# A change to a kernel

A Trainium2 kernel in Tile. Each change is traced through the code before it is run; then its result is given, and at the end why.

## The inputs

From the reference program:

~~~python
D_MODEL = 1024
BATCH = 1
SEQ = 512
DEPTH = 2
HEAD_DIM = 64
A_HEADS = 6
A_PATTERNS = ((128, 1), (512, 4), (2048, 16))
B_HEADS = 5
B_QK_DIM = 32
B_V_DIM = 64
C_HEADS = 5
C_Q_RANK = 192
C_KV_RANK = 128
C_NOPE_DIM = 64
C_ROPE_DIM = 32
C_V_DIM = 64
C_ROPE_THETA = 10000.0
ROPE_THETA = 500000.0
ROPE_FRACTION = 4
IN_COLS = (A_HEADS * HEAD_DIM, A_HEADS * HEAD_DIM, A_HEADS * HEAD_DIM,
           B_HEADS * 2 * B_QK_DIM, B_HEADS * 2 * B_QK_DIM, B_HEADS * B_V_DIM,
           C_Q_RANK, C_KV_RANK, C_ROPE_DIM)
IN_WIDTH = sum(IN_COLS)
MIX_WIDTH = A_HEADS * HEAD_DIM + B_HEADS * B_V_DIM + C_HEADS * C_V_DIM
N_EXPERTS = 16
CAPACITY_FACTOR = 2
EXPERT_FF = 1408
Q_BLOCK = 128
NORM_EPS = 1e-6
SUBLN_EPS = 1e-5
NEG_INF = -1e30
kernel_name = 'hybrid_dilated_diff_mla_ec_encoder'
_drawn_inputs = setup_inputs
def setup_inputs(seed: int = 0) -> dict:
    key = jax.random.key(seed)
    ks = jax.random.split(key, 24)
    f32 = jnp.float32
    def nrm(k, shape, fan_in):
        return jax.random.normal(k, shape, f32) * (fan_in ** -0.5)
    def gain(k, shape):
        return 1.0 + 0.02 * jax.random.normal(k, shape, f32)
    x = jax.random.normal(ks[0], (BATCH, SEQ, D_MODEL), f32)
    offsets = jax.random.randint(ks[1], (BATCH, 1), 0, 1024)
    positions = (jnp.arange(SEQ, dtype=jnp.int32)[None, :] + offsets).astype(jnp.int32)
    return {
        'x': x,
        'positions': positions,
        'attn_norm_g': gain(ks[2], (DEPTH, D_MODEL)),
        'w_in': nrm(ks[3], (DEPTH, D_MODEL, IN_WIDTH), D_MODEL),
        'lam_q1': 0.1 * jax.random.normal(ks[4], (DEPTH, B_QK_DIM), f32),
        'lam_k1': 0.1 * jax.random.normal(ks[5], (DEPTH, B_QK_DIM), f32),
        'lam_q2': 0.1 * jax.random.normal(ks[6], (DEPTH, B_QK_DIM), f32),
        'lam_k2': 0.1 * jax.random.normal(ks[7], (DEPTH, B_QK_DIM), f32),
        'diff_subln_g': gain(ks[8], (DEPTH, B_V_DIM)),
        'mla_q_norm_g': gain(ks[9], (DEPTH, C_Q_RANK)),
        'mla_w_uq': nrm(ks[10], (DEPTH, C_Q_RANK, C_HEADS * (C_NOPE_DIM + C_ROPE_DIM)), C_Q_RANK),
        'mla_kv_norm_g': gain(ks[11], (DEPTH, C_KV_RANK)),
        'mla_w_ukv': nrm(ks[12], (DEPTH, C_KV_RANK, C_HEADS * (C_NOPE_DIM + C_V_DIM)), C_KV_RANK),
        'dil_out_g': gain(ks[13], (DEPTH, A_HEADS * HEAD_DIM)),
        'mla_out_g': gain(ks[14], (DEPTH, C_HEADS * C_V_DIM)),
        'w_out': nrm(ks[15], (DEPTH, MIX_WIDTH, D_MODEL), MIX_WIDTH),
        'ffn_norm_g': gain(ks[16], (DEPTH, D_MODEL)),
        'w_router': nrm(ks[17], (DEPTH, D_MODEL, N_EXPERTS), D_MODEL),
        'w_gate': nrm(ks[18], (DEPTH, N_EXPERTS, D_MODEL, EXPERT_FF), D_MODEL),
        'w_up': nrm(ks[19], (DEPTH, N_EXPERTS, D_MODEL, EXPERT_FF), D_MODEL),
        'w_down': nrm(ks[20], (DEPTH, N_EXPERTS, EXPERT_FF, D_MODEL), EXPERT_FF),
        'final_norm_g': gain(ks[21], (D_MODEL,)),
    }
def setup_inputs(seed=0):
    import zlib
    import numpy as np
    out = dict(_drawn_inputs(seed))
    spreads = {}
    factors = {'lam_q1': 2.934,
     'lam_q2': 7.34,
     'lam_k2': 3.576,
     'diff_subln_g': 4.299,
     'mla_q_norm_g': 4.434,
     'mla_kv_norm_g': 2.698,
     'dil_out_g': 3.372,
     'mla_out_g': 3.927,
     'ffn_norm_g': 3.528,
     'final_norm_g': 2.776}
    for name, (base, spread) in spreads.items():
        noise = np.random.default_rng([zlib.crc32(name.encode()), seed]).standard_normal(out[name].shape)
        drawn = base * np.exp(spread * noise) if base else spread * noise
        out[name] = __import__('jax').numpy.asarray(drawn.astype(out[name].dtype))
    for name, factor in factors.items():
        out[name] = (out[name] * factor).astype(out[name].dtype)
    return out
~~~

## The kernel

This version passes the check below. Parts that the changes do not touch are left out, as marked.

~~~python
import math
from contextlib import ExitStack
import numpy as np
import concourse.bass as bass
import concourse.tile as tile
from concourse import mybir
from concourse.masks import make_identity
from concourse._compat import with_exitstack
F32 = mybir.dt.float32
F32R = mybir.dt.float32r
BF16 = mybir.dt.bfloat16
I32 = mybir.dt.int32
U32 = mybir.dt.uint32
AF = mybir.ActivationFunctionType
ALU = mybir.AluOpType
AX = mybir.AxisListType
PSUM = bass.MemoryType.PSUM
DRAM = bass.MemoryType.DRAM
P = 128
S = 512
D = 1024
L = 2
NT = S // P
KD = D // P
E = 16
FF = 1408
NJ = FF // P
CAP = 64
SLOT = 3072
RING = 3
SEQ = [0, 1, 4, 's0', 2, 3, 's2', 5, 6, 7, 9, 8, 'hx', 10, 11, 's1']
PAD = 168
AFTER = [[2, 3, 5, 8], [1, 5, 7, 10], [2, 3, 6, 9]]
H_ON = 'vvvvavaa'
L_ON = 'ppvvvvvv'
W_AT = [56, 59, 63, 65, 65, 66, 67, 68]
FILL = {65: 3, 66: 3, 67: 6, 68: 6, 69: 6, 70: 3, 71: 1, 72: 3, 73: 3, 74: 3, 75: 3, 76: 3, 62: 1}
SPLIT_IN = [2, 3, 2, 3] + [0, 2, 3] * 3 + [0] + [2, 3] * 4
LAG = 5
ON_DVE = [4, 9, 36, 45, 54]
OC_ON = 'aaaaaaaa'
HQ_ON = 'aaaap'
WHEN = [[(1, 0), (2, 6), (3, 2), (3, 2), (6, 0), (8, 6), (9, 2)], [(1, 0), (2, 6), (3, 2), (4, 2), (6, 2), (7, 6), (8, 4)]]
EVAC = (0, 1)
EXPS = (1, 3)
MIX = (1, 6)
TURN = 3
VALUES = (2, 6)
PREP = [-3, 8, 8, 0, 6]
PLAN = [(0, 1), (1, 1), (2, 2), (3, 2), (4, 2), (0, 0), (1, 2), (5, 2)]
PART_ON = 'vvav'
# ... lines 52 to 57 stand in the diff
FIRST_MARKS = 0
SCATTER_AT = (2, 4)
HALVED = 8
EASE = 5
RES = {}
DIRECT = (3,)
WARM_0 = ()
WARM_A = (256,)
WARM_C = (512, 512)
WARM_P = (512,)
WARM_B = {4: 512, 6: 256}
BOTH = 'aaaaaaaa2222222323333333'
def order_out():
    work = []
    for k in range(KD):
        work += [(t, k, "a") for t in range(3)] + [(0, k, "b"), (0, k, "c")]
        if k == KD - 2:
            work += [(1, q, part) for q in range(KD - 1) for part in "bc"]
    work += [(1, KD - 1, "b"), (1, KD - 1, "c")]
    ks = {"2": [4, 5, 2, 3, 0, 1, 6, 7], "3": [4, 5, 2, 3, 0, 1, 6, 7], "a": [4, 5, 6, 7, 0, 1, 2, 3]}
    for c in BOTH:
        k = ks[c].pop(0)
        work += [(3, k, "a")] if c == "a" else [(int(c), k, "b"), (int(c), k, "c")]
    n = len(work) - HALVED
    return [(*w, (0, 1)) for w in work[:n]] + [(*w, (h,)) for h in range(2) for w in work[n:]]
XT_ACT = ((3, 0), (3, 1))
GROUPS = ((0, 1), (2,), (3,))
PB = 9
RB = 24
SA = 64 ** -0.5
SB = 32 ** -0.5
SC = 96 ** -0.5
BIG = 1.0e30
TWO_PI = 6.283185
INV_A = [1.0, 0.193922758102417, 0.03760603070259094, 0.00729266507551074, 0.001414213445968926,
         0.00027424818836152554, 5.3182957344688475e-05, 1.0313385246263351e-05]
INV_B = [1.0, 0.03760603070259094, 0.001414213445968926, 5.3182957344688475e-05]
INV_C = [1.0, 0.5623413324356079, 0.3162277638912201, 0.17782793939113617, 0.10000000149011612,
         0.05623412877321243, 0.03162277862429619, 0.017782794311642647, 0.009999999776482582,
         0.005623413249850273, 0.003162277862429619, 0.0017782794311642647, 0.0010000000474974513,
         0.000562341301701963, 0.0003162277862429619, 0.00017782794020604342]
SHUF_A = [i ^ 8 if i < 16 else i for i in range(32)]
SHUF_B = [i ^ 4 if i < 8 else i for i in range(32)]
SHUF_C = [i ^ 16 for i in range(32)]
PG_Q, PG_KV, PG_MIX, PG_LAM, PG_WR, PG_FFN, PG_N = 0, 2, 3, 11, 139, 267, 283
CN_INV, CN_MIXS, CN_MIXE, CN_BS, CN_REST, CN_TOK, CN_N = 0, 1, 17, 81, 86, 89, 93
ORDER = [6, 11, 7, 12, 8, 13, 9, 14, 10, 15, 0, 1, 2, 3, 4, 5]
def twelve_bits(v, n):
    out, rest = [], v
    for _ in range(n):
        m, e = math.frexp(rest)
        piece = math.ldexp(math.floor(m * 4096.0), e - 12)
        out.append(piece)
        rest -= piece
    return out
@with_exitstack
def body(ctx, tc, x_in, pos, w_in, w_uq, w_ukv, w_out, w_gate, w_up, w_down, gatt, gfin, params, consts, band, sel, out):
    nc = tc.nc
    cp = ctx.enter_context(tc.tile_pool(name="cp", bufs=1))
    ring = ctx.enter_context(tc.tile_pool(name="ring", bufs=1, reuse_waits="tile"))
    pp = ctx.enter_context(tc.tile_pool(name="pp", bufs=8, space=PSUM))
    dp = ctx.enter_context(tc.tile_pool(name="dp", bufs=1, space=DRAM))
    uid = [0]
    def nm(s):
        uid[0] += 1
        return f"{s}_{uid[0]}"
    def bank():
        return pp.tile([P, 512], F32, tag="ps", name=nm("ps"))
    state = {"extra": None}
    def slot(tag):
        return ring.tile([P, SLOT], F32, tag=tag, name=nm("slot"))
    def load(src):
        v = state["extra"]()
        tc.keep_in_program_order(nc.sync.dma_start(v, src))
        return v[:, :FF], v[:, FF:]
    cn = cp.tile([P, CN_N], F32, name="cn")
    x = cp.tile([P, NT, D], F32, name="x")
    gcol = cp.tile([P, L, KD], F32, name="gcol")
    nc.sync.dma_start(gcol, gatt)
    mhalf = cp.tile([P, 8], F32, name="mhalf")
    nc.vector.memset(mhalf, -0.5)
    ident = cp.tile([P, P], F32, name="ident")
    make_identity(nc, ident)
# ... lines 141 to 146 left out
    xrow_d = [dp.tile([S, D], F32, name=f"xrow_d{l}") for l in range(L)]
# ... lines 148 to 151 left out
    def row_rstd(pool, ss, n, eps):
        v = pool.tile([P, 8], F32, tag="rr", bufs=RB, name=nm("v"))[:, :1]
        nc.vector.tensor_scalar(v, ss, 1.0 / n, eps, op0=ALU.mult, op1=ALU.add)
        return power(pool, v, 1)
    def make_angles(pool):
        iota_i = pool.tile([P, S], I32, tag="P", bufs=PB, name="iota_i")[:, :P]
# ... lines 158 to 161 left out
        w = [pool.tile([P, S], F32, tag="P", bufs=PB, name=f"tabw{i}").rearrange("p (a b) -> p a b", a=4) for i in range(2)]
        pi, ni = w[0][:, 0].bitcast(I32), w[0][:, 1].bitcast(I32)
# ... lines 164 to 177 left out
        def steps():
            yield tc.keep_in_program_order(V.tensor_copy(ang, pi))
            yield V.tensor_scalar(ang, ang, cn[:, CN_INV : CN_INV + 1], None, op0=ALU.mult)
            yield V.tensor_scalar(ah, ang, 4097.0, None, op0=ALU.mult)
# ... lines 182 to 184 left out
            yield V.tensor_scalar(f, ah, c[0], None, op0=ALU.mult)
            yield from frac(f)
            for part, piece in ((al, c[0]), (ah, c[1])):
                yield V.tensor_scalar(u, part, piece, None, op0=ALU.mult)
                yield from frac(u)
                yield V.tensor_add(f, f, u)
            yield V.tensor_scalar(ah, ah, c[2], None, op0=ALU.mult)
            yield V.scalar_tensor_tensor(ah, al, c[1], ah, op0=ALU.mult, op1=ALU.add)
# ... lines 193 to 196 left out
            yield V.tensor_scalar(f, f, 0.25, None, op0=ALU.add)
            yield from wrap(f)
        def sines():
            got = []
            for src, tag in ((f, "w0"), (u, "w1")):
                wide = pool.tile([P, S], F32, tag=tag, name=f"wide_{tag}")
                nc.gpsimd.memset(wide, 0.0)
                for t in range(NT):
                    q = slice(32 * t, 32 * t + 32)
                    nc.scalar.activation(wide[q, t * P : (t + 1) * P], src[q], AF.Sin, scale=TWO_PI)
# ... lines 207 to 209 left out
    def make_tables(tabs, sl, cs, sn):
        for i in range(6):
# ... lines 212 to 214 left out
            if i % 2 == 0:
                nc.vector.tensor_scalar(tabs[i][q], pt[q], cn[q, CN_REST + i // 2 : CN_REST + i // 2 + 1], None, op0=ALU.add)
# ... lines 217 to 219 left out
    def attention(l, ap, wk, op):
        lam_init = 0.8 - 0.6 * math.exp(-0.3 * l)
        tab_c = ap.tile([P, 2, S], F32, name="tab_c")
        pg = ap.tile([P, PG_N], F32, name="pg")
# ... lines 224 to 234 left out
        for tag, bufs, size in (("P", PB, S), ("st", 4, 4 * S), ("lq", 3, 8), ("lp", 4, 8), ("pad", 1, PAD), *((f"pt{i}", 1, 4 * S) for i in range(4)), ("rr", RB, 8), ("w0", 2, S), ("w1", 2, S), ("w2", 2, S), ("w3", 2, S), ("a", 2, E)):
            for _ in range(bufs):
                wk.tile([P, size], F32, tag=tag, bufs=bufs, name=nm("lay"))
        rb = wk.tile([P, S], F32, tag="P", bufs=PB, name="rb")
# ... lines 239 to 256 left out
        def fetch():
            if len(loaded) < len(plan):
                c0, n, _ = plan[len(loaded)]
                v = slot(f"s{(len(loaded) + 2) % RING}")[:, : KD * n].rearrange("p (k f) -> p k f", k=KD)
                cuts = (0, 128, n) if not loaded else (0, n)
                for a, b in zip(cuts, cuts[1:]):
                    tc.keep_in_program_order(nc.sync.dma_start(v[:, :, a:b], w_in[l, :, c0 + a : c0 + b].rearrange("(k p) f -> p k f", p=P)))
                    if l == 0 and not loaded and a == 0:
                        for t in range(NT):
                            tc.keep_in_program_order(nc.sync.dma_start(x[:, t, :], x_in[t * P : (t + 1) * P, :]))
# ... lines 267 to 271 left out
        nc.sync.dma_start(pg, params[l])
# ... lines 273 to 278 left out
        def split(i):
# ... lines 280 to 285 left out
            for a, m in cols:
                src = loaded[gi][:, ks[0] : ks[-1] + 1, a : a + m]
                nc.scalar.copy(w[:, 0, :, o : o + m], src)
                nc.vector.tensor_tensor(w[:, 1, :, o : o + m], src, w[:, 0, :, o : o + m].bitcast(F32), op=ALU.subtract)
                o += m
            return w, o
        def turn_x(t):
            for h in range(2):
                pt = bank()
                for k in range(4):
                    nc.tensor.transpose(pt[:, k * P : (k + 1) * P], x[:, t, (h * 4 + k) * P : (h * 4 + k + 1) * P], ident)
                gx = wk.tile([P, S], F32, tag="P", bufs=PB, name=nm("gx")).rearrange("p (k s) -> p k s", k=4)
                g = gcol[:, l, h * 4 : h * 4 + 4].unsqueeze(2).to_broadcast([P, 4, P])
                hv = xh[:, h * 4 : h * 4 + 4, t * P : (t + 1) * P]
                nc.vector.tensor_tensor(gx, pt.rearrange("p (k s) -> p k s", k=4), g, op=ALU.mult)
                nc.scalar.copy(hv, gx)
                nc.vector.tensor_tensor(xl[h][:, :, t * P : (t + 1) * P], gx, hv.bitcast(F32), op=ALU.subtract)
        def row_norms():
            ss = wk.tile([P, 8], F32, tag="rr", bufs=RB, name=nm("ss"))[:, :NT]
            for t in range(NT):
                junk = wk.tile([P, D], F32, tag="pt1", bufs=1, name=nm("junk"))
                op_ = nc.scalar.activation(junk, x[:, t, :], AF.Square, accum_out=ss[:, t : t + 1])
                tc.keep_in_program_order(op_)
            v = wk.tile([P, 8], F32, tag="rr", bufs=RB, name=nm("v"))[:, :NT]
            nc.vector.tensor_scalar(v, ss, 1.0 / D, 1e-6, op0=ALU.mult, op1=ALU.add)
            return power(wk, v, NT)
        def spread(r):
            b = bank()
            for t in range(NT):
                nc.tensor.transpose(b[:, t * P : (t + 1) * P], r[:, t : t + 1].to_broadcast([P, P]), ident)
            nc.scalar.copy(rb, b)
        def heat(n):
            if n:
                b = bank()
                for _ in range(n):
                    nc.tensor.matmul(b[:, :P], ident, ident, start=True, stop=True)
# ... lines 322 to 330 left out
        def get_lam():
            for i in range(2):
                a = PG_LAM + 64 * i
                tc.keep_in_program_order(nc.vector.tensor_mul(ljunk, pg[:, a : a + 32], pg[:, a + 32 : a + 64]))
                nc.vector.tensor_reduce(lam4[:, i : i + 1], ljunk, axis=AX.X, op=ALU.add)
# ... lines 336 to 338 left out
            tc.keep_in_program_order(nc.vector.tensor_mul(mixg, pg[:, PG_MIX : PG_MIX + 8], cn[:, CN_MIXS + 8 * l : CN_MIXS + 8 * l + 8]))
        def rope(ps, dst, lo, hi, cos, sin, scale, shuf):
            raw = wk.tile([P, S], F32, tag="w0", name=nm("raw"))
            nc.vector.scalar_tensor_tensor(raw[lo:hi], ps, scale, rb[lo:hi], op0=ALU.mult, op1=ALU.mult)
# ... lines 343 to 345 left out
            nc.gpsimd.tensor_tensor(rc[lo:hi], raw[lo:hi], cos[lo:hi], op=ALU.mult)
            nc.vector.tensor_tensor(sw[lo:hi], sw[lo:hi], sin[lo:hi], op=ALU.mult)
            nc.vector.tensor_tensor(dst, rc[lo:hi], sw[lo:hi], op=ALU.add)
# ... lines 349 to 353 left out
        def post_c(i, m):
            def go(b):
                n = min(m, 64) if i == 1 else m
                sq[i] = wk.tile([P, S], F32, tag="P", bufs=PB, name=nm("sq"))
                cqr[i] = wk.tile([P, S], F32, tag="P", bufs=PB, name=nm("cqr"))
                nc.vector.tensor_tensor(cqr[i][:n], b[:n], rb[:n], op=ALU.mult)
# ... lines 360 to 366 left out
        def c_sums():
            nc.gpsimd.tensor_tensor(sq[0][:64], sq[0][:64], sq[1][:64], op=ALU.add)
            ss = wk.tile([P, 8], F32, tag="rr", bufs=RB, name=nm("ss"))
            v = wk.tile([P, 8], F32, tag="rr", bufs=RB, name=nm("v"))
            for j, i, n in ((0, 0, 192), (4, 2, 128)):
                b = bank()
                for t in range(NT):
                    nc.tensor.transpose(b[:, t * P : (t + 1) * P], sq[i][:, t * P : (t + 1) * P], ident)
                nc.vector.tensor_reduce(ss[:, j : j + 4], b.rearrange("p (t c) -> p t c", t=NT), axis=AX.X, op=ALU.add)
                nc.vector.tensor_scalar(v[:, j : j + 4], ss[:, j : j + 4], 1.0 / n, 1e-6, op0=ALU.mult, op1=ALU.add)
            sq["r"] = power(wk, v, 8)
        def c_scale():
            for i0, i1, parts in ((0, 4, ((0, P, PG_Q), (1, 64, PG_Q + 1))), (4, 8, ((2, P, PG_KV),))):
                b = bank()
                for t in range(NT):
                    nc.tensor.transpose(b[:, t * P : (t + 1) * P], sq["r"][:, i0 + t : i0 + t + 1].to_broadcast([P, P]), ident)
                for i, n, g in parts:
                    nc.vector.scalar_tensor_tensor(cqn[i][:n], cqr[i][:n], pg[:n, g : g + 1], b[:n], op0=ALU.mult, op1=ALU.mult)
        def c_values():
            for t in range(NT):
                pv = bank()
                tc.keep_in_program_order(nc.tensor.matmul(pv[:, :320].rearrange("p (h c) -> p h c", h=5), cqn[2][:, t * P : (t + 1) * P], ukv[:, :, 64:128], start=True, stop=True))
                nc.scalar.copy(vC[:, t, :], pv[:, :320])
        def halves(roped):
            hi = wk.tile([P, S], F32R, tag="P", bufs=PB, name=nm("hi"))
            lo = wk.tile([P, S], F32R, tag="P", bufs=PB, name=nm("lo"))
# ... lines 393 to 415 left out
        def at(step, order, fn):
# ... lines 417 to 438 left out
        def head_C(h):
            qk = []
            def prep(n):
# ... lines 442 to 462 left out
                def turn_q():
                    keep["sw"] = sw = wk.tile([P, S], F32, tag="w1", name=nm("sw"))
                    nc.vector.stream_shuffle(sw[64:96], keep["q"][64:96], SHUF_C)
                    nc.gpsimd.tensor_tensor(keep["q"][64:96], keep["q"][64:96], tab_c[64:96, 0], op=ALU.mult)
                def mul_q():
                    V.tensor_tensor(keep["sw"][64:96], keep["sw"][64:96], tab_c[64:96, 1], op=ALU.mult)
                def add_q():
                    V.tensor_tensor(keep["q"][64:96], keep["q"][64:96], keep["sw"][64:96], op=ALU.add)
# ... lines 471 to 478 left out
                for d, o, fn in plan_:
                    at(n + d, o, fn)
# ... lines 481 to 492 left out
        def least(ps, mn, t):
            if t is None:
                nc.vector.tensor_reduce(mn, ps, axis=AX.X, op=ALU.min)
            else:
                o0 = 384 - t * P
                nc.vector.tensor_tensor_reduce(out=ps, in0=ps, in1=bandt[:, o0 : o0 + S], scale=1.0, scalar=3.0e38, op0=ALU.add, op1=ALU.min, accum_out=mn)
        def expo(ps, mn, lcol):
            e = wk.tile([P, S], F32, tag="P", bufs=PB, name=nm("P"))
            nc.scalar.activation(e, ps, AF.Exp, bias=mn, scale=-1.0, accum_out=lcol)
            return e
        def unit(n, score, masked, lcol, maps, keep):
# ... lines 504 to 519 left out
            def mix():
                nc.vector.reciprocal(ls[1], ls[1])
                nc.vector.scalar_tensor_tensor(ls[1], ls[1], neglam, lcol, op0=ALU.mult, op1=ALU.mult)
                nc.vector.scalar_tensor_tensor(es[0], es[1], ls[1], es[0], op0=ALU.mult, op1=ALU.add)
            at(n, 0, scores)
            at(n, 5, maxima)
            at(n + EXPS[0], EXPS[1], exps)
            if maps == 2:
                at(n + MIX[0], MIX[1], mix)
        units = [(m, i, t) for m in range(8) for t in range(NT) for i in range(2)]
        ent, pairs = {}, {}
        def turn(n):
# ... lines 532 to 534 left out
            for kc in range(NT):
                nc.tensor.transpose(b[:, kc * P : (kc + 1) * P], e[:, kc * P : (kc + 1) * P], ident)
# ... lines 537 to 543 left out
            at(n + LAG + EVAC[0], EVAC[1], evac)
        def values(m, s):
# ... lines 546 to 557 left out
            def back():
                keep["t"] = tk = bank()
                for t in range(NT):
                    nc.tensor.transpose(tk[:, t * P : (t + 1) * P], keep["o"][:, t * P : (t + 1) * P], ident)
# ... lines 562 to 564 left out
            def total():
                ss = wk.tile([P, 8], F32, tag="lp", bufs=4, name=nm("ss"))
                nc.vector.tensor_reduce(ss, keep["q"].rearrange("p (g c) -> p g c", c=64), axis=AX.X, op=ALU.add)
                nc.vector.scalar_tensor_tensor(ss, ss, 1.0 / 64, keep["l"], op0=ALU.mult, op1=ALU.add)
                keep["r"] = r = wk.tile([P, 8], F32, tag="lp", bufs=4, name=nm("r"))
                nc.gpsimd.tensor_tensor(r, ss, mhalf, op=ALU.pow)
            def scale():
                keep["y"] = y = wk.tile([P, S], F32, tag="w0", name=nm("y"))
                nc.vector.tensor_tensor(y.rearrange("p (g c) -> p g c", c=64), keep["t"].rearrange("p (g c) -> p g c", c=64), keep["r"].unsqueeze(2).to_broadcast([P, 8, 64]), op=ALU.mult)
            def forth():
                keep["b"] = b = bank()
                for t in range(NT):
                    nc.tensor.transpose(b[:, t * P : (t + 1) * P], keep["y"][:, t * P : (t + 1) * P], ident)
            def place():
                for i in range(2):
                    b, hi, lo = keep["b"][:, 256 * i : 256 * i + 256], oh[m][i], ol[m][i]
                    nc.scalar.activation(hi, b, AF.Copy, scale=mixg[:, m : m + 1])
                    nc.vector.scalar_tensor_tensor(lo, b, mixg[:, m : m + 1], hi.bitcast(F32), op0=ALU.mult, op1=ALU.subtract)
            for (d, o_), fn in zip(WHEN[m == 7], (copy, back, square, total, scale, forth, place)):
                at(s + d, o_, fn)
        for pos, h in enumerate(ORDER):
            first = 8 * (pos // 2)
            n = PREP[0] if pos == 0 else max(PREP[1], first - PREP[2]) if h < 11 else PREP[3] if pos == 3 else first - PREP[4]
            at(n, -1, lambda pos=pos, n=n: heads[pos][0](n))
# ... lines 589 to 595 left out
        def step(n):
            if 0 <= n < last:
                start(n)
            if 0 <= n - LAG < last:
                at(n, TURN, lambda n=n: turn(n - LAG))
                if units[n - LAG][1:] == (1, NT - 1):
                    at(n + VALUES[0], VALUES[1], lambda n=n: values(units[n - LAG][0], n + VALUES[0]))
# ... lines 603 to 609 left out
        held = []
        for i in range(len(chunks)):
# ... lines 612 to 631 left out
            if i == 2:
# ... lines 633 to 636 left out
                else:
                    for q in range(6):
                        rows = slice(0, P) if q < 4 else slice(64, 96)
                        nc.scalar.dma_start(tabs[q][rows], tab_d[q, rows])
# ... lines 641 to 656 left out
        late = op.tile([P, 16, 256], F32R, tag="big", name="oh")
        raw, wh, wl = {}, {}, {}
        def fetch_out(k0, k1, v, queue=nc.sync):
            for j in range(2):
                h, step_ = ORDER[2 * k0 + j], ORDER[2 * k0 + 2 + j] - ORDER[2 * k0 + j] if k1 > k0 + 1 else 1
                src = w_out[l].rearrange("(h r) d -> r h d", r=64)[:, h : h + (k1 - k0 - 1) * step_ + 1 : step_, :]
                queue.dma_start(v[64 * j : 64 * j + 64], src)
            for k in range(k0, k1):
                raw[k] = v[:, k - k0, :]
        va = slot("s0")[:, : 3 * D].rearrange("p (k f) -> p k f", k=3)
        vb = slot("s1")[:, : 3 * D].rearrange("p (k f) -> p k f", k=3)
# ... lines 668 to 670 left out
        soon = ring.tile([P, 12, 256], F32R, tag="s2", name=nm("oh"))
        oh = [(soon[:, m], late[:, m]) for m in range(KD)]
# ... lines 673 to 675 left out
        def split_w(k):
            if k % 2 == 0:
                lo = wk.tile([P, 2, D], F32R, tag="st", bufs=4, name=nm("wl"))
# ... lines 679 to 681 left out
            if k in (2, 4):
                hi = wk.tile([P, 2, D], F32R, tag=f"pt{k // 2 - 1}", bufs=1, name=nm("wh"))
                wh.update({k + i: cut(hi[:, i]) for i in range(2)})
            if k == 6:
                hi = ring.tile([P, 3, D], F32R, tag="s1", name=nm("wh"))
                wh.update({k + i: cut(hi[:, i]) for i in range(2)})
                ol.extend([(v[:, :256], v[:, 256:]) for v in cut(hi[:, 2])])
            for src, hi, lo in zip(cut(raw[k]), wh[k], cut(wl[k])):
                if H_ON[k] == "a":
                    nc.scalar.copy(hi, src)
                else:
                    nc.vector.tensor_copy(hi, src)
                (nc.gpsimd if L_ON[k] == "p" else nc.vector).tensor_tensor(lo, src, hi.bitcast(F32), op=ALU.subtract)
            if k == 2:
                fetch_out(6, 8, slot("s0")[:, : 2 * D].rearrange("p (k f) -> p k f", k=2), nc.gpsimd)
        for k in range(KD):
            at(W_AT[k], 7, lambda k=k: split_w(k))
        blocks = {}
        def product(t, k, parts="abc", halves=(0, 1)):
# ... lines 701 to 703 left out
            hi, lo = oh[k][t // 2][:, q], ol[k][t // 2][:, q]
# ... lines 705 to 713 left out
        def residual(t, h):
            n = 512 // RES.get((t, h), 1)
            for c in range(0, 512, n):
                xv = x[:, t, h * 512 + c : h * 512 + c + n]
                nc.vector.tensor_tensor(xv, blocks[t][1 + h][:, c : c + n], xv, op=ALU.add)
# ... lines 719 to 727 left out
    for l in range(L):
        with ExitStack() as es:
            ap = es.enter_context(tc.tile_pool(name=f"at{l}", bufs=1, reuse_waits="tile"))
# ... lines 731 to 737 left out
                    spots[tag] = [wk.tile([P, size], F32, tag=tag, **({"bufs": 1} if tag == "pt3" else {}), name=nm(name)), 0, size]
# ... lines 739 to 744 left out
            pg = cp.tile([P, 144], F32, tag="pgf", name=nm("pgf"))
            nc.gpsimd.dma_start(pg, params[l, :, PG_WR : PG_WR + 144])
            gf = pg[:, 128:136]
            wr = pg[:, 0:128].rearrange("p (k e) -> p k e", k=KD)
            tc.keep_in_program_order(nc.vector.tensor_tensor(wr, wr, gf.unsqueeze(2).to_broadcast([P, KD, E]), op=ALU.mult))
# ... lines 750 to 767 left out
            nc.vector.tensor_reduce(fold, ident.rearrange("p (g r e) -> p r e g", g=4, r=2)[:, 0], axis=AX.X, op=ALU.add)
# ... lines 769 to 780 left out
            def stats(t):
                v, r = rr(), rstds[:, t : t + 1]
                nc.vector.tensor_add(v, ss[t][:, 0:1], ss[t][:, 1:2])
                nc.vector.tensor_scalar(v, v, 1.0 / D, 1e-6, op0=ALU.mult, op1=ALU.add)
                nc.gpsimd.tensor_tensor(r, v, mhalf[:, :1], op=ALU.pow)
                rs[t] = r
            def logits(t, h):
# ... lines 788 to 791 left out
                for k in range(4):
                    nc.tensor.transpose(pt[:, k * P : (k + 1) * P], x[:, t, (h * 4 + k) * P : (h * 4 + k + 1) * P], ident)
                copy(xT, pt.rearrange("p (k s) -> p k s", k=4))
                def go():
# ... lines 796 to 802 left out
                    for k in range(4):
                        kk = 4 * h + k
                        nc.tensor.matmul(pl[t][32 * k : 32 * k + 32, E : E + P], pg[:, E * kk : E * kk + 32], xT[:, k, :], start=(h == 0), stop=(h == 1))
# ... lines 806 to 810 left out
            def choose(t):
# ... lines 812 to 818 left out
                nc.vector.tensor_scalar(a, a, asum, None, op0=ALU.mult)
                def go():
                    pa = bank()
                    nc.tensor.transpose(pa[:E, :P], a, ident)
# ... lines 823 to 829 left out
            def warm(widths, part=None):
# ... lines 831 to 833 left out
                if part is not None:
# ... lines 835 to 837 left out
            def best(h):
                for i in range(8):
                    o = (7 - i if h == 1 else i) * 8
                    v8 = vals[h][:, o : o + 8]
                    src, dst = (aff, spare)[i % 2][h], (spare, aff)[i % 2][h]
                    if h == 2 and i == 0:
                        src = last["aff"]
                    nc.vector.max(v8, src)
                    if i < 7:
                        nc.vector.match_replace(dst, v8, src, -1.0)
# ... lines 848 to 852 left out
                go[t, h] = logits(t, h)
            def add_up(t):
                if t < NT - 1:
                    go.pop((t, 0))()
                go.pop((t, 1))()
                go[t] = choose(t)
            def settle(t):
                go.pop(t)()
                if t == GROUPS[0][-1]:
                    best(0)
                if t == GROUPS[1][-1]:
                    best(1)
                    for j in range(8):
                        nc.gpsimd.tensor_copy(va[:, 7 - j : CAP : 8], vals[1][:, j:CAP:8])
            def hook(t):
                return [lambda: turn_x(t, 0)], [lambda: turn_x(t, 1), lambda: stats(t)], [lambda: add_up(t)], [lambda: settle(t)]
            def keep_rows(t):
                nc.gpsimd.dma_start(xrow_d[l][t * P : (t + 1) * P, :], x[:, t, :])
            def squares(t):
                keep_rows(t)
                for h in range(2):
                    square(t, h)
            a0, a1, a2 = hook(0), hook(1), hook(2)
            due = []
            for i, (t, k, part, halves) in enumerate(work):
                while due and due[0][0] <= i:
                    for fn in due.pop(0)[2]:
                        fn()
                product(t, k, part, halves)
                if all(q[0] != t for q in work[i + 1 :]):
                    if t < NT - 1:
                        squares(t)
                        due += [(i + 1 + d, t, fns) for d, fns in zip(AFTER[t], (a0, a1, a2)[t])]
                        due.sort(key=lambda q: q[:2])
                if i == len(work) - HALVED - 1:
                    square(NT - 1, 0)
                    turn_x(NT - 1, 0)
                if i == len(work) - HALVED - 1 + EASE:
                    go.pop((NT - 1, 0))()
            t = NT - 1
            warm(WARM_0)
            keep_rows(t)
            square(t, 1)
            turn_x(t, 1)
            for _, _, fns in due:
                for fn in fns:
                    fn()
            warm(WARM_A)
            stats(t)
            add_up(t)
            settle(t)
            warm(WARM_C)
            best(2)
            low = wide[:E, 3 * P : 3 * P + 1]
            nc.vector.tensor_max(va, vals[2], va)
            nc.vector.tensor_reduce(low, va, axis=AX.X, op=ALU.min)
            b = bank()
            nc.tensor.transpose(b[:, :E], low.to_broadcast([E, P]), ident[:E, :E])
            mask = wide[:, P : 2 * P].bitcast(BF16)[:, :P].rearrange("p (t c e) -> p t c e", t=NT, c=2)
            for c, op in enumerate((ALU.is_gt, ALU.is_equal)):
                nc.vector.tensor_tensor(mask[:, :, c, :], a_all, b[:, :E].unsqueeze(1).to_broadcast([P, NT, E]), op=op)
            b = bank()
            rank = b[:, :P].rearrange("p (t c e) -> p t c e", t=NT, c=2)
            flat = mask.rearrange("p t c e -> p t (c e)")
            nc.tensor.matmul(b[:, :P].rearrange("p (t q) -> p t q", t=NT), tri, flat, start=True, stop=False)
            for t in range(NT - 1):
                n = NT - 1 - t
                nc.tensor.matmul(b[:, P - 32 * n : P].rearrange("p (t q) -> p t q", t=n), every, flat[:, t : t + 1, :].to_broadcast([P, n, 32]), start=False, stop=False)
            for t in range(NT):
                nc.tensor.matmul(rank[:, :, 1, :], every, mask[:, t : t + 1, 0, :].to_broadcast([P, NT, E]), start=False, stop=(t == NT - 1))
            both = wide[:, :P].rearrange("p (t c e) -> p t c e", t=NT, c=2)
            nc.vector.scalar_tensor_tensor(both, rank, 1.0, mask, op0=ALU.add, op1=ALU.mult)
            nc.vector.tensor_tensor(code, both[:, :, 0, :], both[:, :, 1, :], op=ALU.add)
        with tc.tile_pool(name=f"fx{l}", bufs=1, reuse_waits="tile") as fx, tc.tile_pool(name=f"fw{l}", bufs=2, side="right", reuse_waits="tile") as fw:
            hold = {"n": 0}
            def wide():
                return fw.tile([P, 2 * FF], F32, tag="hx", bufs=1, name=nm("hx"))
            def xslot(i):
                return fx.tile([P, 2 * FF], F32, tag=f"x{i}", name=nm("xslot"))
            first_x = {i: xslot(i) for i in sorted(q for q in SEQ if isinstance(q, int))}
# ... lines 933 to 947 stand in the diff
            def chosen(dst, p, t0, t1):
                n = t1 - t0
                return nc.vector.tensor_tensor(
                    dst[:, t0:t1].rearrange("p t (e s) -> p t e s", e=2),
                    iota[:, 1:65].unsqueeze(1).unsqueeze(1).to_broadcast([P, n, 2, CAP]),
                    code[:, t0:t1, 2 * p : 2 * p + 2].unsqueeze(3).to_broadcast([P, n, 2, CAP]),
# ... lines 954 to 960 stand in the diff
                    if t < 2:
                        nc.scalar.activation(at_[:, t], at_[:, t], AF.Copy, scale=rstds[:, t : t + 1])
                    elif t % 2 == 0:
                        q = at_[:, t : t + 2]
                        nc.vector.tensor_tensor(q, q, rstds[:, t : t + 2].unsqueeze(2).to_broadcast([P, 2, P]), op=ALU.mult)
                return at_
            def fill(at_, xe, k0, n, pin=False):
                b = bank()
                for k in range(n):
                    c = (k0 + k) * P
                    for t in range(NT):
                        made = nc.tensor.matmul(b[:, k * P : (k + 1) * P], x[:, t, c : c + P], at_[:, t], start=(t == 0), stop=(t == NT - 1))
                        if pin:
# ... lines 974 to 980 stand in the diff
                for t in range(NT):
                    nc.tensor.matmul(g[:, 0:4], o3[:, t].bitcast(F32), info[:, t, p, :], start=(t == 0), stop=(t == NT - 1))
                for t in range(NT):
# ... lines 984 to 1002 stand in the diff
            def results(p, bs):
                hx = wide()
                yh, yl = hx[:, 0:D].bitcast(F32R), hx[:, D : 2 * D].bitcast(F32R)
                for h in range(2):
                    q = slice(h * 512, h * 512 + 512)
                    nc.scalar.activation(yh[:, q], bs[h], AF.Copy, scale=gates[:, p : p + 1])
                    nc.vector.scalar_tensor_tensor(yl[:, q], bs[h], gates[:, p : p + 1], yh[:, q].bitcast(F32), op0=ALU.mult, op1=ALU.subtract)
                return yh, yl
            def scatter(oh, ys, t0):
                for t in (t0, t0 + 1):
                    for h in range(2):
                        b = bank()
                        for part in ys:
                            tc.keep_in_program_order(nc.tensor.matmul(b, oh[:, t * P : (t + 1) * P], part[:, h * 512 : h * 512 + 512], start=(part is ys[0]), stop=(part is ys[1])))
                        xv = x[:, t, h * 512 : h * 512 + 512]
                        nc.vector.tensor_tensor(xv, b, xv, op=ALU.add)
            def take_x(t, h):
                whole[t, h] = bank()
                nc.tensor.matmul(whole[t, h], ident, x[:, t, h * 512 : h * 512 + 512], start=True, stop=False)
            cuts = ((0, 46), (46, 46), (92, 36))
            pending = None
            xe, xg = gathered(), places(0)
            warm(WARM_P)
            for f in EARLY[0]:
                fill(xg, xe, *f)
            ohs = {}
            for p in range(8):
                acc = []
                for w in (w_gate, w_up):
                    bs = [bank() for _ in cuts]
                    acc.append(bs)
                    for k in range(KD):
                        ws = load(w[l, p, k])
                        for b, (q0, qn) in zip(bs, cuts):
                            for i in range(2):
                                tc.keep_in_program_order(nc.tensor.matmul(b[64 * i : 64 * i + 64, : qn * NJ], xe[:, k, 64 * i : 64 * i + 64], ws[i][:, q0 * NJ : (q0 + qn) * NJ], start=(k == 0), stop=(k == KD - 1)))
                        if w is w_gate and p == 0:
                            for f in EARLY[k + 1] if k + 1 < len(EARLY) else ():
                                fill(xg, xe, *f, pin=True)
                            if k == FIRST_MARKS:
# ... lines 1043 to 1049 stand in the diff
                            ohs[p + 1] = marks(p + 1)
                            rows = fetch_rows(p + 1)
                hx = wide()
                hh, hT = hx[:, :FF].rearrange("p (j q) -> p j q", j=NJ), hx[:, FF:].rearrange("p (j s) -> p j s", j=NJ)
                for g, u, (q0, qn) in zip(acc[0], acc[1], cuts):
                    hv = hh[:, :, q0 : q0 + qn].rearrange("p j q -> p q j")
                    nc.scalar.activation(hv, g[:, : qn * NJ].rearrange("p (q j) -> p q j", j=NJ), AF.Silu)
                    nc.vector.tensor_tensor(hv, u[:, : qn * NJ].rearrange("p (q j) -> p q j", j=NJ), hv, op=ALU.mult)
                if p < 7:
                    nxt = gathered()
                    for k0 in (0, 4):
                        turn_rows(rows, nxt, k0)
                for j0, n in ((0, 4), (4, 4), (8, 3)):
                    b = bank()
                    for q in range(n):
                        nc.tensor.transpose(b[:, q * P : (q + 1) * P], hh[:, j0 + q, :], ident)
                    nc.vector.tensor_copy(hT[:, j0 : j0 + n, :], b[:, : n * P].rearrange("p (q s) -> p q s", q=n))
                bs = [bank(), bank()]
                ahead = [(t, h) for t in range(NT - 1) for h in range(2)] if p == 7 else []
                whole = {}
                for lo in range(0, NJ * D, FF):
                    hi = lo + FF
                    ws = load(w_down[l, p, lo // FF])
                    e = lo
                    while e < hi:
                        j, h = e // D, e % D // 512
                        z = min(hi, (e // 512 + 1) * 512)
                        for i in range(2):
                            tc.keep_in_program_order(nc.tensor.matmul(bs[h][64 * i : 64 * i + 64, e % 512 : e % 512 + z - e], hT[:, j, 64 * i : 64 * i + 64], ws[i][:, e - lo : z - lo], start=(j == 0), stop=(j == NJ - 1)))
                        e = z
                    if ahead and lo > 0:
                        take_x(*ahead.pop(0))
                ys = results(p, bs)
                if p < 7:
                    pending = ohs.pop(p), ys
                    xe = nxt
            yh, yl = ys
            oh = ohs.pop(7)
            def put(t, h):
                alone = (t, h) not in whole
                if alone:
                    whole[t, h] = bank()
                for part in (yh, yl):
                    nc.tensor.matmul(whole[t, h], oh[:, t * P : (t + 1) * P], part[:, h * 512 : h * 512 + 512], start=(alone and part is yh), stop=(part is yl))
                return alone
            if l < L - 1:
                for t in range(NT):
                    for h in range(2):
                        xv = x[:, t, h * 512 : h * 512 + 512]
                        if put(t, h):
                            nc.vector.tensor_tensor(xv, whole[t, h], xv, op=ALU.add)
                        else:
                            (nc.scalar.copy if END_ON[2 * t + h] == "a" else nc.vector.tensor_copy)(xv, whole[t, h])
            else:
                rows = [slot(f"s{i}") for i in range(RING)]
                gt = rows[0][:, 0:D]
                nc.scalar.dma_start(gt, gfin.to_broadcast([P, D]))
                outs = [rows[1 + t // 2][:, t % 2 * D : (t % 2 + 1) * D] for t in range(NT)]
                rs = cp.tile([P, 4, NT], F32, name="rs")
                def total(t, h):
                    if (t, h) not in whole:
                        take_x(t, h)
                    put(t, h)
                    nc.scalar.activation(outs[t][:, h * 512 : h * 512 + 512], whole[t, h], AF.Square, scale=D ** -0.5, accum_out=rs[:, h, t : t + 1])
                def norm(t):
                    nc.vector.tensor_scalar(rs[:, 2, t : t + 1], rs[:, 0, t : t + 1], rs[:, 1, t : t + 1], 1e-6, op0=ALU.add, op1=ALU.add)
                    nc.gpsimd.tensor_tensor(rs[:, 3, t : t + 1], rs[:, 2, t : t + 1], mhalf[:, :1], op=ALU.pow)
                def scale_out(t):
                    for h in range(2):
                        q = slice(h * 512, h * 512 + 512)
                        nc.vector.scalar_tensor_tensor(outs[t][:, q], whole[t, h], rs[:, 3, t : t + 1], gt[:, q], op0=ALU.mult, op1=ALU.mult)
                        (nc.sync if h == 0 else nc.scalar).dma_start(out[t * P : (t + 1) * P, q], outs[t][:, q])
                for t in range(NT):
                    total(t, 0)
                    total(t, 1)
                    norm(t)
                    if t > 0:
                        scale_out(t - 1)
                scale_out(NT - 1)
            state["extra"] = None
def shape_constants():
    f32 = np.float32
    consts = np.zeros((P, CN_N), f32)
    for g in range(4):
        consts[32 * g : 32 * g + 28, CN_INV] = INV_A + INV_B + INV_C
# ... lines 1135 to 1159 left out
_INS = ["x", "positions", "w_in", "mla_w_uq", "mla_w_ukv", "w_out", "w_gate", "w_up", "w_down", "gatt", "gfin", "params", "consts", "band", "sel"]
def lay_out(inputs):
    a = {k: np.ascontiguousarray(np.asarray(v)) for k, v in inputs.items()}
    got = {k: a[k] for k in ("w_in", "mla_w_uq", "mla_w_ukv", "w_out")}
    for k in ("w_gate", "w_up"):
        got[k] = np.ascontiguousarray(a[k].reshape(L, E // 2, 2, KD, P, FF).transpose(0, 1, 3, 4, 2, 5)).reshape(L, E // 2, KD, P, 2 * FF)
    got["w_down"] = np.ascontiguousarray(a["w_down"].reshape(L, E // 2, 2, P, KD, FF).transpose(0, 1, 4, 3, 2, 5)).reshape(L, E // 2, KD, P, 2 * FF)
    got["x"] = a["x"].reshape(S, D)
    got["positions"] = a["positions"].reshape(1, S)
    got["gatt"] = np.ascontiguousarray(a["attn_norm_g"].reshape(L, KD, P).transpose(2, 0, 1))
    got["gfin"] = a["final_norm_g"].reshape(1, D)
# ... lines 1171 to 1185 left out
def kernel(**inputs):
# ... lines 1187 to 1195 left out
    args.append(nc.dram_tensor("out_0_dram", (S, D), F32, kind="ExternalOutput").ap())
# ... lines 1197 to 1199 left out
    return r.results[0]["out_0_dram"].reshape(1, S, D)
~~~

## The check

Each version is built for the chip and then run in the instruction-level simulator with its race detector on. The run must end, and the outputs must be finite and agree with the reference within bounds. A version can fail by a data race, a semaphore race, a deadlock, NaN or inf, wrong values, a read of memory that it has not written, or a refusal by the build. The simulator fills memory that was never written with NaN and refuses most reads of bytes that still belong to an earlier tile. Tile gives a tile its slot at its first write; tiles of one tag take their slots in the order in which the code first writes them, while other ready work may be reordered; a deadlock over slots is found when the kernel is built.

## Change 1, to the kernel above

~~~diff
--- before.py
+++ after.py
@@ -52,6 +52,7 @@
 START = [[6, 0, 2, 6, 4], [2, 0, 0, 4, 2]]
 EARLY = [[(0, 1)], [(1, 1), (2, 1)], [(3, 1)], [], []]
 HALF_AT = 3
+ROWS_IN = 6
 END_ON = 'avavav'
 MARK_AT = 6
 VALUES_AT = 9
@@ -933,15 +934,15 @@
             def extra():
                 n = hold["n"]
                 hold["n"] += 1
-                again = [q for q in SEQ if q not in (0, "hx")]
+                again = [q for q in SEQ if q not in (ROWS_IN, "hx")]
                 which = SEQ[n] if n < len(SEQ) else again[(n - len(SEQ)) % len(again)]
                 if isinstance(which, int):
                     return first_x.pop(which) if which in first_x else xslot(which)
                 return wide() if which == "hx" else slot(which)[:, : 2 * FF]
             state["extra"] = extra
-            slots = fw.tile([P, 144], F32, tag="slots", bufs=1, name=nm("slots"))
-            info = slots[:, 0:128].rearrange("p (t g i) -> p t g i", t=NT, g=8)
-            token, scales = slots[:, 128:136].bitcast(I32), slots[:, 136:144]
+            slots = fw.tile([P, 16], F32, tag="slots", bufs=1, name=nm("slots"))
+            info = pg[:, 0:128].rearrange("p (t g i) -> p t g i", t=NT, g=8)
+            token, scales = slots[:, 0:8].bitcast(I32), slots[:, 8:16]
             nc.gpsimd.tensor_copy(info[:, :, :, 0:2], a_all.rearrange("p t (g i) -> p t g i", i=2))
             nc.gpsimd.tensor_copy(info[:, :, :, 2], cn[:, CN_TOK : CN_TOK + NT].unsqueeze(2).to_broadcast([P, NT, 8]))
             nc.gpsimd.tensor_copy(info[:, :, :, 3], rstds.unsqueeze(2).to_broadcast([P, NT, 8]))
@@ -954,7 +955,7 @@
                     op=ALU.is_equal,
                 )
             def places(p):
-                at_ = fw.tile([P, S], F32R, tag="oh", bufs=2, name=nm("at")).bitcast(F32).rearrange("p (t s) -> p t s", t=NT)
+                at_ = fw.tile([P, S], F32R, tag="oh", bufs=3, name=nm("at")).bitcast(F32).rearrange("p (t s) -> p t s", t=NT)
                 for t in (0, 2):
                     chosen(at_, p, t, t + 2)
                 for t in range(NT):
@@ -974,7 +975,7 @@
                             tc.keep_in_program_order(made)
                 nc.vector.tensor_tensor(xe[:, k0 : k0 + n, :], b[:, : n * P].rearrange("p (k s) -> p k s", k=n), gf[:, k0 : k0 + n].unsqueeze(2).to_broadcast([P, n, P]), op=ALU.mult)
             def marks(p):
-                oh = fw.tile([P, S], F32R, tag="oh", bufs=2, name=nm("oh"))
+                oh = fw.tile([P, S], F32R, tag="oh", bufs=3, name=nm("oh"))
                 o3 = oh.rearrange("p (t s) -> p t s", t=NT)
                 tc.keep_in_program_order(chosen(o3, p, 0, NT))
                 b, g = bank(), bank()
@@ -984,19 +985,25 @@
                     nc.tensor.transpose(b[:, t * P : (t + 1) * P], o3[:, t].bitcast(F32), ident)
                 for i in range(2):
                     nc.vector.tensor_copy(gates[64 * i : 64 * i + 64, p : p + 1], g[64 * i : 64 * i + 64, i : i + 1])
-                nc.vector.tensor_copy(token[:, p : p + 1], g[:, 2:3])
+                if p > 0:
+                    nc.vector.tensor_copy(token[:, p : p + 1], g[:, 2:3])
+                else:
+                    nc.vector.tensor_scalar(token[:, p : p + 1], g[:, 2:3], 2.0, 1.0, op0=ALU.mult, op1=ALU.add)
                 nc.vector.tensor_copy(scales[:, p : p + 1], g[:, 3:4])
                 nc.vector.tensor_copy(oh, b)
                 return oh
             def fetch_rows(p):
-                v = xslot(0)[:, :D]
-                nc.gpsimd.indirect_dma_start(v, None, xrow_d[l][:, :], bass.IndirectOffsetOnAxis(token[:, p : p + 1], 0))
+                if p > 0:
+                    v, src = xslot(ROWS_IN)[:, :D], xrow_d[l][:, :]
+                else:
+                    v, src = fw.tile([P, S], F32R, tag="oh", bufs=3, name=nm("rows")).bitcast(F32), xrow_d[l].rearrange("t (h d) -> (t h) d", h=2)
+                nc.gpsimd.indirect_dma_start(v, None, src, bass.IndirectOffsetOnAxis(token[:, p : p + 1], 0))
                 nc.scalar.activation(v, v, AF.Copy, scale=scales[:, p : p + 1])
                 return v
-            def turn_rows(v, xe, k0):
+            def turn_rows(v, xe, k0, c0=0):
                 b = bank()
                 for k in range(4):
-                    tc.keep_in_program_order(nc.tensor.transpose(b[:, k * P : (k + 1) * P], v[:, (k0 + k) * P : (k0 + k + 1) * P], ident))
+                    tc.keep_in_program_order(nc.tensor.transpose(b[:, k * P : (k + 1) * P], v[:, (k0 - c0 + k) * P : (k0 - c0 + k + 1) * P], ident))
                 nc.vector.tensor_tensor(xe[:, k0 : k0 + 4, :], b.rearrange("p (k s) -> p k s", k=4), gf[:, k0 : k0 + 4].unsqueeze(2).to_broadcast([P, 4, P]), op=ALU.mult)
             def gathered():
                 return fw.tile([P, KD, P], F32, tag="xe", bufs=1, name=nm("xe"))
@@ -1043,7 +1050,7 @@
                                 ohs[0] = marks(0)
                                 rows = fetch_rows(0)
                             if k == HALF_AT:
-                                turn_rows(rows, xe, 4)
+                                turn_rows(rows, xe, 4, 4)
                         if w is w_gate and k in SCATTER_AT and pending is not None:
                             scatter(*pending, 2 * SCATTER_AT.index(k))
                         if w is w_gate and k == MARK_AT and p < 7:
~~~

### Trace

1. The hunks, in order.
- New constant `ROWS_IN = 6`.
- `extra`: `again` drops 6 and "hx" instead of 0 and "hx". This touches the load ring over tags x0..x11 and s0..s2.
- `slots` shrinks from [P,144] to [P,16]. `info` moves to `pg[:, 0:128]` (pool cp, tag "pgf"). `token` becomes columns 0:8 and `scales` columns 8:16.
- `places` and `marks`: tag "oh" goes from bufs 2 to 3.
- `marks`: for p = 0, `token[:, 0:1]` is written as 2·g+1 by `tensor_scalar` from PSUM into an I32 view.
- `fetch_rows`: p > 0 uses `xslot(6)`. p = 0 uses a [P,512] tile of tag "oh", gathered from `xrow_d` viewed as (t h) d.
- `turn_rows` gains `c0`, and the call at `HALF_AT` passes `c0 = 4`.

2. Does `info` in `pg` destroy live data? Columns 0:128 of `pg` are `wr`, and `gf = pg[:, 128:136]` lies outside them, so `fill` and `turn_rows` still read intact gains. The router matmuls read within `pg[:, E * kk : E * kk + 32]`. For kk = 7 that is 112:144, inside the 144 columns. All of them are traced through `add_up(t)` before the fx pool opens. The `nc.gpsimd.tensor_copy(info...)` writes follow as write-after-read on one tile, which Tile orders. Fields 0:2, 2 and 3 cover all four i for 4×8 groups, giving 128 columns, so `info[:, t, p, :]` is fully written before `marks` reads it. In layer 1 a new "pgf" tile takes the single slot after layer 0's last `marks(7)` and last `gf` read. These lie in layer 0 and wait on nothing in layer 1, so no cycle forms.

3. `slots`: `token[:, p]` and `scales[:, p]` are written in `marks(p)` before `fetch_rows(p)` reads them, for p = 0..7, in eight columns each. If a left-out line still indexed `slots[:, 128:...]`, it would be among the diff's lines, and none is.

4. The half-row gather for p = 0. `xrow_d[l]` is [512,1024], and the view is [1024,512], where row 2t+1 is `x[t, 512:1024]`. Token 0 gives row 1, token 255 gives row 511, and token 511 gives row 1023, the last valid row. An empty slot has an all-zero one-hot column, so g = 0 and the row is 1, in range. The value 2·g+1 ≤ 1023 is exact in fp32. The operand is one PSUM tensor input with two immediates, legal on VectorE, and the SBUF output is 4-byte. `keep_rows(t)` wrote all four row blocks in full. The view keeps offset 0 and contiguous 2048-byte rows.

5. `turn_rows(rows, xe, 4, 4)` reads columns (4−4+k)·128, so 0:128, 128:256, 256:384 and 384:512, which fills the 512-wide tile exactly. These are model columns 512:1024, blocks 4..7. They are written to `xe[:, 4:8]` and scaled by `gf[:, 4:8]`, matching what the old code took from columns 512:1024 of the full row. `EARLY` fills blocks 0, 1, 2 and 3 at the start and after k = 0 and k = 1. The call at k = 3 precedes the k = 4 matmul that first reads `xe[:, 4]`. For p > 0, `c0 = 0` and `v` is 1024 wide as before.

6. Is the new tile's dtype legal? The tile is declared F32R and viewed `.bitcast(F32)`. The Trainium skill's page "DMA: Bandwidth & Descriptors" states that a float32r destination always casts and that casts belong to GpSimd. Here the access pattern is F32 on both sides and the issuer is GpSimd, so both readings are allowed. The following `activation` writes F32 and the transposes read F32 with the F32 `ident`. No F32R matmul reads this tile. `places` uses the same view. Any builder check on DMA writes into such a tile is not printed.

7. Slots of tag "oh", three of them. First writes come in this order: `at` (places), `oh0` (k = 0), `rows0` (k = 0), `oh1` (p = 0, k = 6), `oh2` (p = 1, k = 6).
- The first three take slots A, B and C.
- `at` is last read by the `fill` after k = 1, and `rows0` at k = 3, so `oh1` finds a slot free.
- `oh0` is last read by `scatter` at p = 1, k = 4, before `oh2` at k = 6.
- From then on at most `oh_p` and `oh_{p+1}` are live, plus the one just released.
- At p = 7 only `oh6` (until k = 4) and `oh7` are live.

8. The load ring. Each p makes 24 loads (8 gate, 8 up, 8 down). `SEQ` has 16 entries, and `again` = [0,1,4,s0,2,3,s2,5,7,9,8,10,11,s1] has 14. Load n = 8 (p = 0, w_up, k = 0) takes `first_x.pop(6)`. But `fetch_rows(1)` runs at w_gate, k = `MARK_AT` = 6, after load n = 6, and calls `xslot(6)`. That creates a second tile of tag x6 and writes it first. The pool fx has `bufs=1`. In the old code, `first_x[0]` was loaded at n = 0 and finished before any `xslot(0)` rows were written.

9. Following it through. `first_x[6]` was created earlier, but a tile gets its slot at its first write, and tiles of one tag are first written in code order. So `rows1` takes the x6 slot at p = 0, k = 6, and holds it until its last readers. Those are the transposes in `turn_rows(rows, nxt, k0)` under `if p < 7`, after the w_up loop. Load n = 8 must wait for that release.

10. Can those transposes run before the w_up matmuls? The transposes carry `tc.keep_in_program_order`, and so do the w_up matmuls, which stand earlier in the code on TensorE. The k = 0 w_up matmuls read `ws` from load n = 8. The cycle is:
- load 8 waits for the release of `rows1`;
- the release waits for the transposes;
- the transposes are pinned behind the w_up matmuls;
- the matmuls wait for load 8.

A second edge backs this up. `nxt = gathered()` has tag "xe" with `bufs=1`, so its write waits for every w_up matmul that reads `xe`. Without the pin, the eight transposes could still release `rows1` into two free banks, with six held by `acc`. The pin is what closes the cycle.

11. Could the marks come later than n = 8? The line `if w is w_gate and k == MARK_AT and p < 7:` is printed as context, and w_gate for p = 0 covers n = 0..7. So `rows1` is always written before load 8, on every schedule.

12. Later trips. x6 is absent from `again`, so `rows2..rows7` follow one another on x6, each released before the next k = 6. Space changes by +2048 bytes for "oh" and −512 bytes for `slots` per partition, a net 1536. The total cannot be formed from the printed lines.

13. Weighing. Steps 2 to 7 close. Steps 8 to 11 give a cycle over the single x6 slot in layer 0, p = 0, that does not depend on the schedule. A deadlock over slots is found at build. A space refusal from the extra 1536 bytes is possible but not shown. The forecast is a deadlock.

Verdict before the run: it deadlocks (chance of passing: 14 in 100).

### Result

The version deadlocked.

~~~text
DeadlockException: Deadlock detected!
Tile pgf_1916_8546 (needed by I-8547, InstDMACopy from kernel.py::747) is waiting for a slot of tag 'pgf' of pool 'cp' (bufs=1); all of that tag's slots are held by pgf_726_2942.
Tile xslot_782_3328 (needed by I-3485, InstDMACopy from kernel.py::132) is waiting for a slot of tag 'x6' of pool 'fx0' (bufs=1); all of that tag's slots are held by xslot_809_3470.
If the tiles on a line above must be live at the same time, raise bufs= for their tag or give some of them another tag.
  line 1204, in kernel: with tile.TileContext(nc) as tc:
~~~

## Trying a fix

Steps 8 to 10 found it: `xslot_809_3470` is `rows1` on x6; `xslot_782_3328`, wanted by I-3485, is load 8. Line `pgf` is layer 1 stalled behind layer 0. `ROWS_IN` must name a tag loaded before p = 0, k = 6; x1, load 1, qualifies and keeps rows off x0.

~~~diff
--- before.py
+++ after.py
@@ -53,5 +53,5 @@
 EARLY = [[(0, 1)], [(1, 1), (2, 1)], [(3, 1)], [], []]
 HALF_AT = 3
-ROWS_IN = 6
+ROWS_IN = 1
 END_ON = 'avavav'
 MARK_AT = 6
~~~

Load 1 fills x1 and its matmuls stand before k = 6, so `rows1` takes a slot already used, and load 8 finds x6 free. `again` still has 14 entries, with 0 where the old list had 1, so every s tag keeps its old place; x0 returns at load 16. The `pgf` wait should end with layer 0. A remaining risk is the half-row gather, not yet simulated. Chance of passing: 87 in 100.

The patched version passed the check.

The run confirms that rows in x1 remove the cycle, and that the half-row gather and the extra bytes pass; the patched version was not run on a chip. It cures the fault. One constant changes: x6 rejoins the load ring, x1 leaves it after load 1, and x0 still returns, as in change 1. Against the earlier kernel, the load ring differs only in that load 16 and every fourteenth load after it take x0 in place of x1. The word "must" above is too strict: a tag that no load uses would break the cycle too, at the cost of its space (not run).

## Why change 1 failed

The deciding rule is Tile's, as the check states it: a slot is given at the first write, in code order, not at the `tile()` call. So creating `first_x[6]` early reserved nothing. The earlier kernel fetched its rows at the same points, but into x0, whose load 0 and the matmuls that read it stand earlier in the code. `ROWS_IN = 1` restores that order on x1.

On a chip. The build stops while the instructions are being ordered, so no program exists and nothing reaches a chip.

The trace in hindsight. The trace's forecast was right. Steps 8 and 9 and the four links of the cycle in step 10 decided it; the counts hold (16 entries, 14 in `again`, load 8 takes 6).

Step 10 is false in "Without the pin, the eight transposes could still release `rows1` into two free banks, with six held by `acc`". The three `w_up` banks are first written by matmuls that need load 8, so `acc` holds three. The transposes' banks share tag "ps" and come later in code order, so the cycle closes without the pin too (not run), and "The pin is what closes the cycle" is false as well. The second edge that step 10 names holds back the write of `nxt`, not the transposes that release `rows1`, so it does not delay that release.

Step 2 is false in "All of them are traced through `add_up(t)`": the one for t = 3, h = 0 is called by `go.pop((NT - 1, 0))()` in the loop over `work`. That too stands before the fx pool opens, so the conclusion holds.

Step 3 is false in "it would be among the diff's lines": a line that the change leaves alone need not stand in the diff. Step 6 left a builder check open, and step 13 the space. The patched version keeps the 16-column `slots`, the F32R rows tile and the 1536 extra bytes, which settles these doubts for the build and the simulator.

To carry over. When a change moves a tile onto another tag, list the first writes of that tag in code order, including tiles created early and written late. Where a tile finds every slot of the tag held, check that at least one holder's last use does not depend on that tile's write.
